# A change to a kernel

A Trainium2 kernel in raw Bass. Each change is traced through the code before it is run; then its result is given, and at the end why.

## The inputs

From the reference program:

~~~python
D_MODEL = 1024
BATCH = 1
SEQ = 256
DEPTH = 2
N_MIXERS = 2
N_GDN_LAYERS = (DEPTH + 1) // 2
N_SB_LAYERS = DEPTH // 2
GDN_HEAD_DIM = 128
GDN_QK_HEADS = D_MODEL // 128
GDN_V_HEADS = 2 * GDN_QK_HEADS
GDN_KEY_DIM = GDN_QK_HEADS * GDN_HEAD_DIM
GDN_VAL_DIM = GDN_V_HEADS * GDN_HEAD_DIM
GDN_CONV_K = 4
GDN_CONV_DIM = 2 * GDN_KEY_DIM + GDN_VAL_DIM
GDN_IN_DIM = GDN_CONV_DIM + GDN_VAL_DIM + 2 * GDN_V_HEADS
GDN_CHUNK = 64
SB_HEAD_DIM = 128
SB_HEADS = D_MODEL // SB_HEAD_DIM
SB_DIM = SB_HEADS * SB_HEAD_DIM
SB_BLOCK = 128
FF_DIM = 7 * D_MODEL // 2
N_EXPERTS = 8
TOP_K = 2
DEEPNORM_ALPHA = (2.0 * DEPTH) ** 0.25
DEEPNORM_BETA = (8.0 * DEPTH) ** -0.25
LN_EPS = 1e-5
RMS_EPS = 1e-6
kernel_name = 'hybrid_gdn_stickbreak_moe_deepnorm'
~~~

The reference program's inputs, by name, type and shape:

~~~text
x: float32 [1, 256, 1024]
gdn_w_in: float32 [1, 1024, 6176]
gdn_conv_w: float32 [1, 4, 4096]
gdn_a_log: float32 [1, 16]
gdn_dt_bias: float32 [1, 16]
gdn_norm_w: float32 [1, 128]
gdn_w_out: float32 [1, 2048, 1024]
sb_w_in: float32 [1, 1024, 3072]
sb_w_out: float32 [1, 1024, 1024]
ffn_w_gate: float32 [1, 1024, 3584]
ffn_w_up: float32 [1, 1024, 3584]
ffn_w_down: float32 [1, 3584, 1024]
moe_router: float32 [1, 1024, 8]
moe_w_gate: float32 [1, 8, 1024, 3584]
moe_w_up: float32 [1, 8, 1024, 3584]
moe_w_down: float32 [1, 8, 3584, 1024]
ln_g: float32 [2, 2, 1024]
ln_b: float32 [2, 2, 1024]
~~~

## The kernel

This version passes the check below. Parts that the changes do not touch are left out, as marked.

~~~python
from contextlib import ExitStack
import concourse.bass as bass
from concourse import mybir
ALU = mybir.AluOpType
ACT = mybir.ActivationFunctionType
AX_X = mybir.AxisListType.X
F32 = mybir.dt.float32
F32R = mybir.dt.float32r
I32 = mybir.dt.int32
ds = bass.ds
P = 128
SEQ = 256
NT = SEQ // P
D = 1024
KD = D // P
QK = 8
# ... lines 17 to 26 left out
NE = 8
# ... lines 28 to 36 left out
GRAW = 4
# ... lines 38 to 51 left out
CHUNKS = [("k", 0), ("k", 1), ("q", 0), ("q", 1), ("z", 0), ("z", 1), ("v", 0), ("v", 1), ("v", 2), ("v", 3), ("z", 2), ("z", 3)]
CHUNK_COL = {"q": 0, "k": QK * P, "v": 2 * QK * P, "z": Z0}
CHUNK_BANK = [0, 2, 0, 2, 0, 2, 0, 2, 0, 2, 0, 0]
CONVS = [c for c, (kind, _) in enumerate(CHUNKS) if kind != "z"]
# ... lines 56 to 62 left out
    def __init__(self, sem, names, lead=False):
        self.sem = sem
# ... lines 65 to 67 left out
    def after(self, name, turn=0):
        return turn * len(self.names) + self.names.index(name) + 1 + self.lead
def hybrid_trunk(nc, x, gdn_w_in, gdn_conv_w, gdn_a_log, gdn_dt_bias, gdn_norm_w, gdn_w_out,
                 sb_w_in, sb_w_out, ffn_w_gate, ffn_w_up, ffn_w_down,
                 moe_router, moe_w_gate, moe_w_up, moe_w_down, ln_g, ln_b, out):
    with ExitStack() as ctx:
        def sb(name, shape, dt=F32, where=ctx):
            return where.enter_context(nc.sbuf_tensor(name, shape, dt))
        def sem(name):
            return ctx.enter_context(nc.semaphore(name))
# ... lines 78 to 86 left out
        rw = sb("rw", [P, KD, NE])
        rwh = sb("rwh", [P, KD, NE], F32R)
        rwl = sb("rwl", [P, KD, NE], F32R)
# ... lines 90 to 94 left out
        ps = ctx.enter_context(nc.psum_tensor("ps", [P, 8, 512], F32))
# ... lines 96 to 104 left out
        xT0h = sb("xT0h", [P, KD, SEQ], F32R, pa)
        xT0l = sb("xT0l", [P, KD, SEQ], F32R, pa)
# ... lines 107 to 117 left out
        ssqk, sk, ssqq = (sb(n, [P, NT, QK], F32, gdn) for n in ("ssqk", "sk", "ssqq"))
# ... lines 119 to 178 left out
        before = sb("before", [P, NE, NE], F32, fm)
# ... lines 180 to 188 left out
        fm.close()
        by_slot = nc.dram_tensor("by_slot", (ROUNDS * P, D), F32, kind="Internal").ap()
# ... lines 191 to 196 stand in the diff
        tokens_done = sem("tokens_done")
        x_in = [sem(f"x_in{t}") for t in range(NT)]
# ... lines 199 to 203 left out
        gdn_in = [sem(f"gdn_in{i}") for i in range(GRAW)]
# ... lines 205 to 210 left out
        kt_done, ktok_done, ksq_done, den_done = (sem(n) for n in ("kt_done", "ktok_done", "ksq_done", "den_done"))
        seg_done, segsum_done, kk_done, exp_done, mask_done, lower_done = (
            sem(n) for n in ("seg_done", "segsum_done", "kk_done", "exp_done", "mask_done", "lower_done"))
        kq_done, attn_done, qt_done, qsq_done, qe_done = (sem(n) for n in ("kq_done", "attn_done", "qt_done", "qsq_done",
# ... lines 215 to 241 left out
        R_act = Stages(sem("R_act"), ["rwh", "ex"])
        R_dve = Stages(sem("R_dve"), ["rwl", "z", "bf", "ba", "lgT", "lg", "m1", "eq1", "ca", "i1", "oh1", "l2",
# ... lines 244 to 254 left out
        def unit_hi(j):
            s = j % DEEP if j >= U_MOE else j % SPLIT
            return w_hi[:, s, :] if s < SPLIT else w_hi_more[:, s - SPLIT, :]
        def unit_lo(j):
            s = j % DEEP if j >= U_MOE else j % SPLIT
            return w_lo[:, s, :] if s < SPLIT else w_lo_more[:, s - SPLIT, :]
        def units(j, turn=0):
            return j + 6 * turn + 1 + CREDIT
        def raw_slot(j):
            return raw[:, (j - U_FFN + GRAW) % RAW if j >= U_FFN else j % GRAW, :]
# ... lines 265 to 270 left out
        def _(sp):
            def load(j, turn, src, k):
                sp.wait_ge(lo_done, units(j - (RAW if j >= U_FFN else GRAW), turn))
                sp.dma_start(raw_slot(j).rearrange("p (k n) -> p k n", k=k), src).then_inc(raw_sem(j), 16)
# ... lines 275 to 347 left out
            sp.wait_ge(R_dve.sem, R_dve.after("ni"))
# ... lines 349 to 353 left out
            for j in (U_MOE, U_MOE + 1):
                sp.wait_ge(lo_done, units(j - RAW, FC * n))
                sp.dma_start(raw_slot(j)[:, 0:NE], moe_router[0, 0:P, :]).then_inc(raw_sem(j), 16)
# ... lines 357 to 361 left out
        def _(pool):
# ... lines 363 to 407 left out
            for j in range(SUB - 1):
# ... lines 409 to 418 left out
                nc.gpsimd.tensor_tensor(rest, rest, tmp, ALU.subtract).then_inc(sub_step, 1)
# ... lines 420 to 435 left out
            pool.wait_ge(R_dve.sem, R_dve.after("si"))
            for k in range(TOPK):
                for t in range(NT):
                    at = bass.IndirectOffsetOnAxis(ap=sloti[:, k * NT + t:k * NT + t + 1], axis=0)
                    nc.gpsimd.indirect_dma_start(out=by_slot, out_offset=at, in_=X[:, t, :], in_offset=None)\
                      .then_inc(sent, 16)
            pool.wait_ge(R_dve.sem, R_dve.after("p2"))
            for k in range(TOPK):
                for t in range(NT):
                    at = bass.IndirectOffsetOnAxis(ap=sloti[:, k * NT + t:k * NT + t + 1], axis=0)
                    nc.gpsimd.indirect_dma_start(out=meta_by_slot, out_offset=at, in_=metas[:, k, t, :], in_offset=None)\
                      .then_inc(meta_sent, 16)
            nc.gpsimd.iota(tokens[:], pattern=[[1, SEQ]], base=1, channel_multiplier=0,
                           allow_small_or_imprecise_dtypes=True).then_inc(tokens_done, 1)
# ... lines 450 to 455 stand in the diff
            act.dma_start(baw, gdn_w_in[0, :, BA0:BA0 + 32].rearrange("(k p) n -> p k n", p=P)).then_inc(small_in, 16)
            act.dma_start(cwr, gdn_conv_w[0].rearrange("j (c p) -> (j c) p", p=P)).then_inc(small_in, 16)
# ... lines 458 to 460 left out
            act.dma_start(rw[:], moe_router[0].rearrange("(k p) n -> p k n", p=P)).then_inc(small_in, 16)
            def hi(j, turn=0):
                act.wait_ge(raw_sem(j), raw_count(j, turn))
                if j < U_MOE + SPLIT and isinstance(turn, int) and turn == 0:
                    act.wait_ge(unit_used, units(j - SPLIT))
                elif j < U_MOE + DEEP and isinstance(turn, int) and turn == 0:
                    act.wait_ge(T_pe.sem, T_pe.after("o1"))
                else:
                    act.wait_ge(unit_used, units(j - (DEEP if j >= U_MOE else SPLIT), turn))
                nc.scalar.activation(unit_hi(j), raw_slot(j), ACT.Copy).then_inc(hi_done, 1)
            def transposed(k, t, th, banks):
                for half in range(2):
                    act.wait_ge(xt_pe, 4 * k + 2 * t + half + 1)
                    nc.scalar.activation(th[:, 4 * half:4 * half + 4, t * P:(t + 1) * P],
                                         ps[:, banks[t] + half, :].rearrange("p (k s) -> p k s", s=P),
                                         ACT.Copy).then_inc(xt_hi, 1)
            def layer_norm(k, th=None, banks=None):
                nc.scalar.activation(warm[:, k], rw[:, 0, 0:1], ACT.Sqrt, scale=0.0)
# ... lines 479 to 486 left out
            for t in range(NT):
                transposed(0, t, xT0h, (4, 6))
            def first_tap(n):
                c = CONVS[n]
                kind, i = CHUNKS[c]
                tile, bank = CHUNK_COL[kind] // P + 4 * i, CHUNK_BANK[c]
                cacc = cacc_qk[:, n % 2] if n < 4 else cacc_v[n % 2]
                act.wait_ge(S_dve.sem, S_dve.after("cw"))
                act.wait_ge(unit_used, units(2 * c + 1))
                if n == 4:
                    act.wait_ge(qt_done, 4)
                elif n > 5:
                    act.wait_ge(vt_done, n - 5)
                for m in range(4):
                    last = nc.scalar.activation(cacc[:, m, :], ps[:, bank + m // 2, (m % 2) * SEQ:(m % 2 + 1) * SEQ], ACT.Copy,
                                                scale=cw[:, 3 * 32 + tile + m:3 * 32 + tile + m + 1])
                last.then_inc(tap_done, 1)
            def conv_silu(n):
                kind, i = CHUNKS[CONVS[n]]
                act.wait_ge(conv_done, 12 * (n + 1))
                if kind == "v":
                    nc.scalar.activation(cacc_v[n % 2], cacc_v[n % 2], ACT.Silu).then_inc(silu_done, 1)
                else:
                    dst = (kT if kind == "k" else qT)[:, :, 4 * i:4 * i + 4, :].rearrange("p t m d -> p m t d")
                    nc.scalar.activation(dst, cacc_qk[:, n % 2].rearrange("p m (t d) -> p m t d", d=P), ACT.Silu)\
                      .then_inc(silu_done, 1)
            def gate(i):
                c = ZS[i]
                act.wait_ge(unit_used, units(2 * c + 1))
                if i == 2:
                    act.wait_ge(u64_done, 4)
                nc.scalar.activation(zs[i // 2][:, :, (i % 2) * 512:(i % 2) * 512 + 512],
                                     ps[:, CHUNK_BANK[c]:CHUNK_BANK[c] + 2, :], ACT.Silu).then_inc(z_done, 1)
            def squares(done, count, bank, dst, t, h0, sem_, before):
                act.wait_ge(done, count)
                act.wait_ge(sem_, before)
                for h in range(4):
                    last = nc.scalar.activation(square[:, h * P:(h + 1) * P], ps[:, bank, h * P:(h + 1) * P], ACT.Square,
                                                accum_out=dst[:, t, h0 + h:h0 + h + 1])
                last.then_inc(sem_, 1)
            def decay(p):
                t, half = PASSES[p]
                for s, gr in enumerate((2 * half, 2 * half + 1)):
# ... lines 530 to 552 stand in the diff
            nc.scalar.activation(axdt[:], xdt[:], ACT.Abs).then_inc(S_act.sem, 1)
            act.wait_ge(S_act.sem, S_act.after("ax"))
            nc.scalar.activation(axdt[:], axdt[:], ACT.Exp, scale=-1.0).then_inc(S_act.sem, 1)
# ... lines 556 to 595 stand in the diff
            act.wait_ge(x32_done, 1)
# ... lines 597 to 606 stand in the diff
            act.wait_ge(t11_b, 1)
            nc.scalar.activation(t11[bb, :, 0:SUB], ps[bb, 4:6, :].rearrange("p b (h c) -> p (b h) c", c=SUB), ACT.Copy)\
              .then_inc(t11_w, 1)
            hi(21)
            def level64(src, dst, i, **kw):
                return nc.scalar.activation(dst, ps[src, 4 + i, :].rearrange("p (h c) -> p h c", c=64), ACT.Copy, **kw)
# ... lines 613 to 616 left out
            first_tap(7)
# ... lines 618 to 621 left out
            conv_silu(7)
            hi(23)
            def w0_out(gr):
# ... lines 625 to 627 left out
                nc.scalar.activation(ab[:, gr % 2, 0], ps[:, 4 + gr, :], ACT.Copy).then_inc(w0s_done, 1)
            def state_out(gr):
                act.wait_ge(S_done, gr + 1)
                nc.scalar.activation(ab[:, gr % 2, 1], ps[:, 4 + gr, :], ACT.Copy).then_inc(Ss_done, 1)
            def q1_out(gr):
                act.wait_ge(QS_done, gr + 1)
                act.wait_ge(r_done, gr + 1)
                for h in range(HPG):
                    last = nc.scalar.activation(vh[:, gr, 1, h, :], ps[:, 2 + gr % 2, h * P:(h + 1) * P], ACT.Copy,
                                                scale=eg1[:, HPG * gr + h:HPG * gr + h + 1])
                last.then_inc(q1_done, 1)
            def w1_out(gr):
                act.wait_ge(w1_done, gr + 1)
                nc.scalar.activation(ab[:, gr % 2, 1], ps[:, 4 + gr, :], ACT.Copy).then_inc(w1s_done, 1)
# ... lines 642 to 653 left out
            def out_hi(c):
                act.wait_ge(ot_done, c + 1)
                if c > 3:
                    act.wait_ge(unit_used, units(U_OUT + c - 4))
# ... lines 658 to 711 left out
            def silu(S, n, gate, hs, banks):
                act.wait_ge(unit_used, gate)
                act.wait_ge(S["t"], n + 1)
                nc.scalar.activation(hs[:], ps[:, banks, :], ACT.Silu).then_inc(S["s"], 1)
            def hidden(S, n, hTh, banks):
                act.wait_ge(S["t"], n + 2)
                nc.scalar.activation(hTh[:].rearrange("p t m d -> p t (m d)"), ps[:, banks, :], ACT.Copy).then_inc(S["hh"], 1)
# ... lines 719 to 740 left out
            def chunk(c, bank, i):
                act.wait_ge(unit_used, units(U_SBIN + 2 * c + 1, i))
                nc.scalar.activation(qkv[:, :, i * 1536 + c * 512:i * 1536 + c * 512 + 512], ps[:, bank:bank + 2, :],
                                     ACT.Copy).then_inc(B_act.sem, 1)
# ... lines 745 to 793 left out
            act.wait_ge(R_dve.sem, R_dve.after("df"))
            nc.scalar.activation(rs["ex"][:], rs["df"][:], ACT.Exp).then_inc(R_act.sem, 1)
            def expert_rows(r):
                for half in range(2):
                    act.wait_ge(K_pe.sem, K_pe.after(f"x{half}", r))
                    nc.scalar.activation(xeh[:, 4 * half:4 * half + 4, :].rearrange("p k s -> p (k s)"), ps[:, half, :],
                                         ACT.Copy).then_inc(K_act.sem, 1)
            def output_hi(r):
                act.wait_ge(scattered, r + 1)
                act.wait_ge(unit_used, units(U_MOE + 5, FC * r + FC - 1))
                nc.scalar.activation(Yh[:], ps[:, 2:4, :].rearrange("p b n -> p (b n)"), ACT.Copy,
                                     scale=meta[:, ds(r, 1), 0:1].rearrange("p a b -> p (a b)")).then_inc(yh_done, 1)
            def chunk(n, gate, turn, before_silu=None, ahead=False):
# ... lines 807 to 813 left out
                silu(moe, n, gate, hs1, slice(0, 1))
# ... lines 815 to 817 left out
            def round_(r, before_silu=None, ahead=False):
                chunk(FC * r, units(U_MOE + 1, FC * r), FC * r, before_silu, ahead)
                with act.Fori(1, FC) as c:
                    chunk(FC * r + c, units(U_MOE - 1, FC * r + c), FC * r + c)
# ... lines 822 to 825 left out
            act.wait_ge(R_dve.sem, R_dve.after("ni"))
# ... lines 827 to 832 left out
        def _(pe):
            pe.sem_inc(unit_used, CREDIT)
            pe.sem_inc(scattered, 1)
            for S in (dense, moe):
                pe.sem_inc(S["t"], 1)
            def split3(o, lh, ll, rh, rl, start, stop):
# ... lines 839 to 844 stand in the diff
                    o = ps[:, bank + m // 2, (m % 2) * SEQ:(m % 2 + 1) * SEQ]
                    for k in range(4):
                        kk, w = half * 4 + k, slice(k * 512 + m * P, k * 512 + m * P + P)
                        nc.tensor.matmul(o, unit_hi(j)[:, w], xh[:, kk, :], start=kk == 0 and m % 2 == 0, stop=False,
                                         skip_group_check=True)
                        nc.tensor.matmul(o, unit_hi(j)[:, w], xl[:, kk, :], start=False, stop=False, skip_group_check=True)
                        last = nc.tensor.matmul(o, unit_lo(j)[:, w], xh[:, kk, :], start=False, stop=kk == KD - 1,
                                                skip_group_check=True)
                last.then_inc(unit_used, 1)
            def wide_tile(j, half, bank, t, xh, xl):
                for k in range(4):
                    kk, w = half * 4 + k, slice(k * 512, (k + 1) * 512)
                    last = split3(ps[:, bank, :], xh[:, kk, t * P:(t + 1) * P], xl[:, kk, t * P:(t + 1) * P],
                                  unit_hi(j)[:, w], unit_lo(j)[:, w], kk == 0, kk == KD - 1)
                return last
            def wide(j, turn, half, banks, xh, xl):
                pe.wait_ge(lo_done, units(j, turn))
                for t, bank in enumerate(banks):
                    last = wide_tile(j, half, bank, t, xh, xl)
                return last.then_inc(unit_used, 1)
            def wide_first(j, k, banks, xh, xl, before=None):
                for t, bank in enumerate(banks):
                    if before:
                        before(t)
                    for half in range(2):
                        pe.wait_ge(xt_lo, 4 * k + 2 * t + half + 1)
                        if t == 0:
                            pe.wait_ge(lo_done, units(j + half))
                        last = wide_tile(j + half, half, bank, t, xh, xl)
                        if t == NT - 1:
                            last.then_inc(unit_used, 1)
            def deep(j, turn, banks, lhs, start, stop, final=False):
                pe.wait_ge(lo_done, units(j, turn))
                for t, bank in enumerate(banks):
                    for half in range(2):
                        for k in range(2):
                            w = slice(k * D + half * 512, k * D + half * 512 + 512)
                            lh, ll = lhs(t, k)
                            last = split3(ps[:, bank + half, :], lh, ll, unit_hi(j)[:, w], unit_lo(j)[:, w],
# ... lines 884 to 886 left out
                return last.then_inc(unit_used, 1)
# ... lines 888 to 894 left out
            def transpose_normalized(k, banks):
                return lambda t: transpose_x(banks, t, ln_dve[k].sem, ln_dve[k].after(f"b{t}"))
            pe.wait_ge(cst_step, CST_IDENT)
            for t in range(NT):
                transpose_x((4, 6), t, x_in[t], 16)
            def unit(j):
                c, half = j // 2, j % 2
                bank = CHUNK_BANK[c]
                kind, i = CHUNKS[c]
                if half == 0:
                    n = CONVS.index(c) if kind != "z" else None
                    if 2 <= c < 6:
                        pe.wait_ge(conv_done, 12 * (c - 1))
                    elif 6 <= c < 8:
                        pe.wait_ge(z_done, c - 5)
                    elif 8 <= c < 11:
                        pe.wait_ge(vh_done, 2 * (c - 7))
                    elif c == 11:
# ... lines 913 to 919 stand in the diff
            def k_to_tokens(i):
                pe.wait_ge(silu_done, i + 1)
                for t in range(NT):
                    for h in range(4):
                        last = nc.tensor.transpose(ps[:, 4 + 2 * i + t, h * P:(h + 1) * P], kT[:, t, 4 * i + h, :], IDENT)
                    last.then_inc(kt_done, 1)
            def lower(p):
                t, half = PASSES[p]
                for s, gr in enumerate((2 * half, 2 * half + 1)):
                    n = 2 * p + s
                    pe.wait_ge(seg_done, n + 1)
                    if p == 0:
                        pe.wait_ge(ktok_done, 1)
                        pe.wait_ge(ksq_done, NT)
# ... lines 934 to 939 left out
                elif p == 1:
# ... lines 941 to 947 left out
            def v_to_tokens(gr):
                bank = CHUNK_BANK[6 + gr]
                pe.wait_ge(silu_done, 4 + gr + 1)
                for t in range(NT):
                    for h in range(HPG):
                        last = nc.tensor.transpose(ps[:, bank + t, h * P:(h + 1) * P], cacc_v[gr % 2][:, h, t * P:(t + 1) * P],
                                                   IDENT)
                last.then_inc(vt_done, 1)
            for j in range(2):
                unit(j)
# ... lines 958 to 960 left out
            for k in range(KD):
# ... lines 962 to 974 stand in the diff
            pe.wait_ge(cst_step, CST)
            unit(6)
            pe.wait_ge(S_dve.sem, S_dve.after("g"))
            pe.wait_ge(ksq_done, 2 * NT)
            nc.tensor.matmul(ps[:, 7, 0:VH], LE, g[:, 1, :], start=True, stop=True)
            nc.tensor.matmul(ps[:, 7, VH:2 * VH], GT, g[:, 0, :], start=True, stop=True).then_inc(S_pe.sem, 1)
            lower(0)
            unit(7)
            lower(1)
            unit(8)
            lower(2)
            unit(9)
            lower(3)
            unit(10)
            unit(11)
            pe.wait_ge(silu_done, 4)
            pe.wait_ge(exp_done, 2 * len(PASSES))
            for p, (t, half) in enumerate(PASSES):
# ... lines 993 to 996 left out
                                            start=True, stop=True)
# ... lines 998 to 1012 stand in the diff
            pe.wait_ge(unpacked, 1)
            pe.wait_ge(qsq_done, 4)
            for p in range(2):
                up, down = slice(64 * p, 64 * p + SUB), slice(64 * p + SUB, 64 * p + 64)
                for h in heads:
# ... lines 1018 to 1025 stand in the diff
                pe.wait_ge(y32_done, 2)
                for h in heads:
# ... lines 1028 to 1042 stand in the diff
            low, high = slice(0, 64), slice(64, P)
            for h in heads:
                last = nc.tensor.matmul(at(4, high, h, 64), tt[low, h, high], t11[low, h, :], start=True, stop=True,
# ... lines 1046 to 1052 stand in the diff
                last = nc.tensor.matmul(at(4, low, h, 64), t11[high, h, :], tt[high, h, high], start=True, stop=True,
# ... lines 1054 to 1061 stand in the diff
                return last
            def per_pair(bank, lhs, rhs):
# ... lines 1064 to 1106 left out
            def project_out(u):
                pe.wait_ge(otl_done, u + 1)
                if u == 0:
                    pe.wait_ge(z_done, 4)
                    pe.wait_ge(o1_done, 2)
                deep(U_OUT + u, 0, (0, 4), lambda t, k: (oTh[:, u % 4, k, t * P:(t + 1) * P], oTl[:, u % 4, k, t * P:(t + 1) * P]),
                     u == 0, u == OUT_UNITS - 1, u == OUT_UNITS - 1)
            w0(0)
            unit(22)
            state(0)
            w0(1)
            unit(23)
# ... lines 1119 to 1199 left out
            def scores(grp):
                pe.wait_ge(T_act.sem, T_act.after(f"q{grp}"))
                pe.wait_ge(T_dve.sem, T_dve.after(f"k{grp}"))
                for h in range(4):
                    bank = 4 * grp + h
                    nc.tensor.matmul(ps[:, bank, 0:SEQ], kTs[:, grp, h, 0:P], qTs[:, grp, h, :], start=True, stop=False,
                                     skip_group_check=True)
# ... lines 1207 to 1222 left out
            for grp in range(2):
                pe.wait_ge(T_dve.sem, T_dve.after(f"mb{grp}"))
                for h in range(4):
                    bank = 4 * grp + h
                    nc.tensor.matmul(ps[:, bank, 0:SEQ], NGE, spl[:, grp, h, 0:SEQ], start=False, stop=False,
                                     skip_group_check=True)
                    nc.tensor.matmul(ps[:, bank, P:SEQ], NONES, spl[:, grp, h, SEQ:384], start=False, stop=False,
                                     skip_group_check=True)
                    last = nc.tensor.matmul(ps[:, bank, SEQ:384], NGE, spl[:, grp, h, SEQ:384], start=False, stop=True,
                                            skip_group_check=True)
                last.then_inc(T_pe.sem, 1)
            for grp in range(2):
                pe.wait_ge(T_dve.sem, T_dve.after(f"nb{grp}"))
                for h in range(4):
                    c = 2 * D + (4 * grp + h) * P
                    bank = 4 * grp + h
                    nc.tensor.matmul(ps[:, bank, 0:SEQ], qkv[:, 0, c:c + P], spl[:, grp, h, 0:SEQ], start=True, stop=False,
                                     skip_group_check=True)
# ... lines 1241 to 1250 left out
            pe.wait_ge(R_dve.sem, R_dve.after("rwl"))
# ... lines 1252 to 1255 left out
            pe.wait_ge(R_dve.sem, R_dve.after("lgT"))
# ... lines 1257 to 1259 left out
            pe.wait_ge(R_dve.sem, R_dve.after("mask"))
# ... lines 1261 to 1274 left out
            def scatter(r):
                pe.wait_ge(back_done, r + 1)
                pe.wait_ge(yl_done, r + 1)
                for t in range(NT):
                    for half in range(2):
                        w = slice(half * 512, half * 512 + 512)
                        o = ps[:, 4 + 2 * t + half, :]
                        nc.tensor.matmul(o, back[:, t * P:(t + 1) * P], Yh[:, w], start=False, stop=False,
                                         skip_group_check=True)
                        last = nc.tensor.matmul(o, back[:, t * P:(t + 1) * P], Yl[:, w], start=False, stop=False,
                                                skip_group_check=True)
# ... lines 1286 to 1323 left out
            pe.wait_ge(R_dve.sem, R_dve.after("mask"))
# ... lines 1325 to 1327 left out
            pe.wait_ge(R_dve.sem, R_dve.after("ni"))
# ... lines 1329 to 1333 left out
        def _(dve):
            V = nc.vector
            dve.sem_inc(lo_done, CREDIT)
            for S in (dense, moe):
                dve.sem_inc(S["h"], 1)
                dve.sem_inc(S["hl"], 1)
            def lo(j, turn=0):
                dve.wait_ge(hi_done, j + 6 * turn + 1)
                V.tensor_tensor(unit_lo(j), raw_slot(j), unit_hi(j).bitcast(F32),
                                ALU.subtract).then_inc(lo_done, 1)
            def transposed(k, t, th, tl, banks):
                for half in range(2):
                    dve.wait_ge(xt_hi, 4 * k + 2 * t + half + 1)
                    v = (slice(None), slice(4 * half, 4 * half + 4), slice(t * P, (t + 1) * P))
                    V.tensor_tensor(tl[v], ps[:, banks[t] + half, :].rearrange("p (k s) -> p k s", s=P),
                                    th[v].bitcast(F32), ALU.subtract).then_inc(xt_lo, 1)
            def layer_norm(k, y_banks, y_unit, th=None, tl=None, banks=None):
                L, A = ln_dve[k], ln_act[k]
                def residual(t):
# ... lines 1353 to 1356 left out
                    else:
                        dve.wait_ge(unit_used, units(y_unit))
# ... lines 1359 to 1367 left out
                def scaled(t):
                    dve.wait_ge(A.sem, A.after(f"sd{t}"))
                    V.reciprocal(rstd[:, t], sdev[:, t]).then_inc(L.sem, 1)
                    V.scalar_tensor_tensor(out=X[:, t], in0=X[:, t], scalar=mv[:, t, 0:1], in1=lnrow[:, 0, :],
                                           op0=ALU.subtract, op1=ALU.mult).then_inc(L.sem, 1)
# ... lines 1373 to 1388 left out
            def convolve(n):
                c = CONVS[n]
                kind, i = CHUNKS[c]
                tile, bank = CHUNK_COL[kind] // P + 4 * i, CHUNK_BANK[c]
                cacc = cacc_qk[:, n % 2] if n < 4 else cacc_v[n % 2]
                for s, j in ((1, 2), (2, 1), (3, 0)):
                    for m in range(4):
                        src = ps[:, bank + m // 2, (m % 2) * SEQ:(m % 2 + 1) * SEQ]
                        w = cw[:, j * 32 + tile + m:j * 32 + tile + m + 1]
                        if s == 1:
                            dve.wait_ge(tap_done, n + 1)
                        else:
                            dve.wait_ge(conv_done, 12 * n + 4 * (s - 2) + m + 1)
                        V.scalar_tensor_tensor(out=cacc[:, m, s:], in0=src[:, 0:SEQ - s], scalar=w, in1=cacc[:, m, s:],
                                               op0=ALU.mult, op1=ALU.add).then_inc(conv_done, 1)
            def k_tokens(i):
                dve.wait_ge(ksq_done, NT * i + 1)
                V.tensor_copy(ktok[:, 4 * i:4 * i + 4, :].rearrange("p h d -> p (h d)"), ps[:, 4 + 2 * i, :])\
                 .then_inc(ktok_done, 1)
            def denominators(half):
                dve.wait_ge(ksq_done, NT * (half + 1))
                k, v = slice(4 * half, 4 * half + 4), slice(8 * half, 8 * half + 8)
                V.tensor_scalar(den[:, :, v].rearrange("p t (h r) -> p t h r", r=2),
                                ssqk[:, :, k].unsqueeze(3).broadcast_to([P, NT, 4, 2]), RMS_EPS, None, ALU.add)\
                 .then_inc(den_done, 1)
                dve.wait_ge(den_done, 3 * half + 1)
                V.tensor_tensor(den[:, :, v], den[:, :, v], onepeb[:, :, v], ALU.mult).then_inc(den_done, 1)
                dve.wait_ge(den_done, 3 * half + 2)
                V.reciprocal(cc[:, :, v], den[:, :, v]).then_inc(den_done, 1)
# ... lines 1418 to 1421 left out
            def lower(p):
                t, half = PASSES[p]
                for s in range(2):
                    gr = group(t, 2 * half + s)
                    dve.wait_ge(kk_done, p + 1)
                    dve.wait_ge(mask_done, 2 * (2 * p + s) + 2)
                    V.tensor_tensor(by_pair(tt[:, gr, :]), by_pair(et[:, gr, :]),
                                    pairs(ps[:, 6 + p % 2, 2 * s * P:2 * (s + 1) * P]), ALU.mult).then_inc(lower_done, 1)
            def attention(p):
                t, half = PASSES[p]
                dve.wait_ge(kq_done, p + 1)
                for s in range(2):
                    gr = group(t, 2 * half + s)
                    V.tensor_tensor(by_pair(et[:, gr, :]), by_pair(et[:, gr, :]),
                                    pairs(ps[:, 4 + p, 2 * s * P:2 * (s + 1) * P]), ALU.mult).then_inc(attn_done, 1)
            def v_scaled(gr):
                bank = CHUNK_BANK[6 + gr]
                dve.wait_ge(S_act.sem, S_act.after("sk"))
                dve.wait_ge(vt_done, gr + 1)
                for t in range(NT):
# ... lines 1442 to 1518 stand in the diff
            V.transpose(out=ttc.rearrange("p h i -> p i h"), in_=inv).then_inc(unpacked, 1)
            v_scaled(1)
            dd = slice(96, P)
            dve.wait_ge(x32_done, 2)
# ... lines 1523 to 1531 stand in the diff
            low, high = slice(0, 64), slice(64, P)
            def level64(src, i):
# ... lines 1534 to 1537 left out
            convolve(7)
# ... lines 1539 to 1542 left out
            v_scaled(3)
# ... lines 1544 to 1585 left out
            def out_lo(c):
                dve.wait_ge(oth_done, c + 1)
                V.tensor_tensor(oTl[:, c % 4].rearrange("p a b -> p (a b)"), ps[:, (2, 6)[c % 2], :],
                                oTh[:, c % 4].rearrange("p a b -> p (a b)").bitcast(F32), ALU.subtract).then_inc(otl_done, 1)
# ... lines 1590 to 1633 left out
            def hidden(S, n, up, hs, banks):
                dve.wait_ge(unit_used, up)
                dve.wait_ge(S["s"], n + 2)
                V.tensor_tensor(hs[:], hs[:], ps[:, banks, :], ALU.mult).then_inc(S["h"], 1)
            def hidden_lo(S, n, hTh, hTl, banks):
                dve.wait_ge(S["hh"], n + 2)
                V.tensor_tensor(hTl[:].rearrange("p t m d -> p t (m d)"), ps[:, banks, :],
                                hTh[:].rearrange("p t m d -> p t (m d)").bitcast(F32), ALU.subtract).then_inc(S["hl"], 1)
# ... lines 1642 to 1691 left out
            for grp in range(2):
                dve.wait_ge(T_act.sem, T_act.after(f"oh{grp}"))
                V.tensor_tensor(aTl[:, 4 * grp:4 * grp + 4, :], ps[:, 4 * grp:4 * grp + 4, 0:SEQ],
                                aTh[:, 4 * grp:4 * grp + 4, :].bitcast(F32), ALU.subtract).then_inc(T_dve.sem, 1)
# ... lines 1696 to 1698 left out
            def step(name, ins):
                ins.then_inc(R_dve.sem, 1)
                dve.wait_ge(R_dve.sem, R_dve.after(name))
# ... lines 1702 to 1746 left out
            dve.wait_ge(R_act.sem, R_act.after("ex"))
# ... lines 1748 to 1767 left out
            def output_lo(r):
# ... lines 1769 to 1772 left out
                V.scalar_tensor_tensor(out=Yl[:], in0=ps[:, 2:4, :].rearrange("p b n -> p (b n)"),
                                       scalar=meta[:, ds(r, 1), 0:1].rearrange("p a b -> p (a b)"), in1=Yh[:].bitcast(F32),
                                       op0=ALU.mult, op1=ALU.subtract).then_inc(yl_done, 1)
# ... lines 1776 to 1820 left out
~~~

## The check

Each version is built for the chip and then run in the instruction-level simulator with its race detector on. The run must end, and the outputs must be finite and agree with the reference within bounds. A version can fail by a data race, a semaphore race, a deadlock, NaN or inf, wrong values, a read of memory that it has not written, or a refusal by the build. The simulator fills memory that was never written with NaN and refuses most reads of bytes that still belong to an earlier tile. The race detector takes semaphore waits and drains, with what follows from them, as order. Queue order serves between TensorE's matmuls and transposes, except in the row-tile case below; on another engine it does not order a compute instruction's write after an earlier compute instruction's read, whatever the distance. It also counts as data races, when nothing orders them, two engines on one PSUM bank and 32-partition quadrant, reads included; two matmuls from different row tiles of one tiling mode into one bank and quadrant; and two Pool instructions in which different Q7 cores both read or both write the same 16 partitions, the cores being counted from each operand's start partition. A wait on an engine's compute instruction covers its earlier compute instructions. Most reads of SBUF or PSUM bytes last written under another tensor's name are refused, padding included.

## Change 1, to the kernel above

~~~diff
--- before.py
+++ after.py
@@ -191,6 +191,7 @@
         meta_by_slot = nc.dram_tensor("meta_by_slot", (ROUNDS * P, 2), F32, kind="Internal").ap()
         raw_in = [sem(f"raw_in{i}") for i in range(RAW)]
         hi_done = sem("hi_done")
+        first_hi = sem("first_hi")
         lo_done = sem("lo_done")
         unit_used = sem("unit_used")
         zeroed, sent, meta_sent, meta_in, rows_sem = (sem(n) for n in ("zeroed", "sent", "meta_sent", "meta_in", "rows_sem"))
@@ -450,6 +451,7 @@
         @block.scalar
         def _(act):
             act.sem_inc(B_act.sem, B_act.lead)
+            act.sem_inc(hi_done, 1)
             for S in (dense, moe):
                 act.sem_inc(S["s"], 1)
                 act.sem_inc(S["hh"], 1)
@@ -530,23 +532,19 @@
                     act.wait_ge(segsum_done, 2 * p + s + 1)
                     nc.scalar.activation(et[:, group(t, gr), :].rearrange("p h d -> p (h d)"), ps[:, 4 + s, :], ACT.Exp)\
                       .then_inc(exp_done, 1)
-            hi(0)
+            act.wait_ge(gdn_in[0], 16)
+            for k in range(4):
+                nc.scalar.activation(unit_hi(0)[:, k * 512:k * 512 + 512], raw_slot(0)[:, k * 512:k * 512 + 512], ACT.Copy)\
+                  .then_inc(first_hi, 1)
             hi(1)
+            hi(2)
             act.wait_ge(small_in, SMALL)
             nc.scalar.activation(bah[:], baw, ACT.Copy).then_inc(S_act.sem, 1)
-            nc.scalar.activation(rwh[:], rw[:], ACT.Copy).then_inc(R_act.sem, 1)
-            hi(2)
             hi(3)
             first_tap(0)
             hi(4)
+            conv_silu(0)
             hi(5)
-            conv_silu(0)
-            first_tap(1)
-            hi(6)
-            for t in range(NT):
-                squares(kt_done, t + 1, 4 + t, ssqk, t, 0, ksq_done, t)
-            hi(7)
-            conv_silu(1)
             act.wait_ge(S_dve.sem, S_dve.after("ba"))
             nc.scalar.activation(onepeb[:], ba[:, :, 0:VH], ACT.Exp, scale=-1.0).then_inc(S_act.sem, 1)
             act.wait_ge(S_dve.sem, S_dve.after("xdt"))
@@ -556,40 +554,47 @@
             nc.scalar.activation(negA[:], negA[:], ACT.Exp).then_inc(S_act.sem, 1)
             act.wait_ge(S_act.sem, S_act.after("ex"))
             nc.scalar.activation(lsp[:], axdt[:], ACT.Ln, bias=1.0).then_inc(S_act.sem, 1)
-            hi(8)
+            first_tap(1)
+            for t in range(NT):
+                squares(kt_done, t + 1, 4 + t, ssqk, t, 0, ksq_done, t)
+            hi(6)
+            conv_silu(1)
+            hi(7)
             first_tap(2)
             for t in range(NT):
                 squares(kt_done, NT + t + 1, 6 + t, ssqk, t, 4, ksq_done, NT + t)
             act.wait_ge(S_pe.sem, S_pe.after("gl"))
             nc.scalar.activation(eg1[:], ps[:, 7, 0:VH], ACT.Exp).then_inc(S_act.sem, 1)
             nc.scalar.activation(kdec[:], ps[:, 7, VH:2 * VH], ACT.Exp).then_inc(S_act.sem, 1)
+            decay(0)
+            hi(8)
+            decay(1)
             hi(9)
-            decay(0)
+            decay(2)
+            decay(3)
             hi(10)
+            nc.scalar.activation(rwh[:], rw[:], ACT.Copy).then_inc(R_act.sem, 1)
+            conv_silu(2)
             first_tap(3)
-            decay(1)
-            hi(11)
-            decay(2)
-            hi(12)
-            decay(3)
             act.wait_ge(den_done, 6)
             nc.scalar.activation(sk[:], ssqk[:], ACT.Sqrt, bias=RMS_EPS).then_inc(S_act.sem, 1)
-            conv_silu(2)
+            hi(11)
             conv_silu(3)
             gate(0)
+            hi(12)
             hi(13)
+            gate(1)
             hi(14)
-            gate(1)
+            first_tap(4)
             hi(15)
+            conv_silu(4)
+            hi(16)
+            first_tap(5)
             for p, (t, half) in enumerate(PASSES):
                 squares(qt_done, p + 1, 4 + p, ssqq, t, 4 * half, qsq_done, p)
-            first_tap(4)
-            hi(16)
-            conv_silu(4)
             hi(17)
-            first_tap(5)
+            conv_silu(5)
             hi(18)
-            conv_silu(5)
             bb = slice(SUB, 2 * SUB)
             act.wait_ge(unpacked, 1)
             nc.scalar.activation(t11[bb, :, bb], t11[bb, :, 0:SUB], ACT.Copy).then_inc(t11_b, 1)
@@ -597,10 +602,10 @@
             nc.scalar.activation(y32[bb].rearrange("p h c -> p (h c)"), ps[bb, 4:6, :].rearrange("p b n -> p (b n)"), ACT.Copy,
                                  scale=-1.0).then_inc(y32_done, 1)
             hi(19)
+            first_tap(6)
             act.wait_ge(u32_done, 1)
             nc.scalar.activation(tt[0:SUB, :, bb], ps[0:SUB, 4:6, :].rearrange("p b (h c) -> p (b h) c", c=SUB), ACT.Copy)\
               .then_inc(t32_done, 1)
-            first_tap(6)
             hi(20)
             conv_silu(6)
             act.wait_ge(w_done, 1)
@@ -839,6 +844,21 @@
                 nc.tensor.matmul(o, lh, rh, start=start, stop=False, skip_group_check=True)
                 nc.tensor.matmul(o, lh, rl, start=False, stop=False, skip_group_check=True)
                 return nc.tensor.matmul(o, ll, rh, start=False, stop=stop, skip_group_check=True)
+            def stationary_first(bank, xh, xl):
+                def at(m):
+                    return ps[:, bank + m // 2, (m % 2) * SEQ:(m % 2 + 1) * SEQ]
+                for k in range(4):
+                    pe.wait_ge(first_hi, k + 1)
+                    for m in range(4):
+                        w = unit_hi(0)[:, k * 512 + m * P:k * 512 + m * P + P]
+                        nc.tensor.matmul(at(m), w, xh[:, k, :], start=k == 0 and m % 2 == 0, stop=False, skip_group_check=True)
+                        nc.tensor.matmul(at(m), w, xl[:, k, :], start=False, stop=False, skip_group_check=True)
+                pe.wait_ge(lo_done, units(0))
+                for m in range(4):
+                    for k in range(4):
+                        last = nc.tensor.matmul(at(m), unit_lo(0)[:, k * 512 + m * P:k * 512 + m * P + P], xh[:, k, :],
+                                                start=False, stop=False, skip_group_check=True)
+                last.then_inc(unit_used, 1)
             def stationary(j, half, bank, xh, xl):
                 pe.wait_ge(lo_done, units(j))
                 for m in range(4):
@@ -913,7 +933,9 @@
                         pe.wait_ge(z_done, 3)
                 if j < 2:
                     pe.wait_ge(xt_lo, 3 + j)
-                if kind == "z":
+                if j == 0:
+                    stationary_first(bank, xT0h, xT0l)
+                elif kind == "z":
                     wide(j, 0, half, (bank, bank + 1), xT0h, xT0l)
                 else:
                     stationary(j, half, bank, xT0h, xT0l)
@@ -962,13 +984,13 @@
                 last = split3(ps[0:32, 6, 0:SEQ], bah[:, k, :], bal[:, k, :], xT0h[:, k, :], xT0l[:, k, :], k == 0, k == KD - 1)
             last.then_inc(S_pe.sem, 1)
             unit(2)
-            unit(3)
             pe.wait_ge(S_dve.sem, S_dve.after("baT"))
             for t in range(NT):
                 last = nc.tensor.transpose(ps[:, 7, t * 32:t * 32 + 32], baT[:, t * P:(t + 1) * P], IDENT[0:32, 0:32])
             last.then_inc(S_pe.sem, 1)
+            unit(3)
+            k_to_tokens(0)
             unit(4)
-            k_to_tokens(0)
             unit(5)
             pe.wait_ge(S_dve.sem, S_dve.after("ba"))
             k_to_tokens(1)
@@ -998,15 +1020,17 @@
                 last.then_inc(kq_done, 1)
             unit(12)
             unit(13)
+            unit(14)
+            unit(15)
+            v_to_tokens(0)
             for p, (t, half) in enumerate(PASSES):
                 pe.wait_ge(attn_done, 2 * p + 2)
                 for h in range(4):
                     last = nc.tensor.transpose(ps[:, 4 + p, h * P:(h + 1) * P], qT[:, t, 4 * half + h, :], IDENT)
                 last.then_inc(qt_done, 1)
-            unit(14)
-            v_to_tokens(0)
-            unit(15)
             unit(16)
+            unit(17)
+            v_to_tokens(1)
             heads = range(NT * VH)
             def at(bank, rows, h, w):
                 return ps[rows, bank + h * w // 512, h * w % 512:h * w % 512 + w]
@@ -1018,8 +1042,7 @@
                     last = nc.tensor.matmul(at(4 + 2 * p, down, h, SUB), tt[up, h, down], t11[up, h, 0:SUB], start=True,
                                             stop=True, skip_group_check=True)
                 last.then_inc(x32_done, 1)
-            v_to_tokens(1)
-            unit(17)
+            unit(18)
             pe.wait_ge(unpacked, 2)
             for p in range(2):
                 up, down = slice(64 * p, 64 * p + SUB), slice(64 * p + SUB, 64 * p + 64)
@@ -1028,15 +1051,15 @@
                     last = nc.tensor.matmul(at(4 + 2 * p, up, h, SUB), y32[down, h, :], ttc[down, h, :], start=True, stop=True,
                                             skip_group_check=True)
                 last.then_inc(u32_done, 1)
-            unit(18)
+            unit(19)
+            v_to_tokens(2)
             pe.wait_ge(t32_done, 2)
             down = slice(SUB, 64)
             for h in heads:
                 last = nc.tensor.matmul(at(4, down, h, SUB), ttc[down, h, :], y32[down, h, :], start=True, stop=True,
                                         skip_group_check=True)
             last.then_inc(w_done, 1)
-            v_to_tokens(2)
-            unit(19)
+            unit(20)
             pe.wait_ge(t11_zero, 1)
             pe.wait_ge(t11_w, 1)
             pe.wait_ge(diag_done, 4)
@@ -1046,7 +1069,8 @@
                                         skip_group_check=True)
                 if h % 8 == 7:
                     last.then_inc(x64_done, 1)
-            unit(20)
+            unit(21)
+            v_to_tokens(3)
             for h in heads:
                 if h % 8 == 0:
                     pe.wait_ge(y64_done, 4)
@@ -1054,8 +1078,6 @@
                                         skip_group_check=True)
                 if h % 8 == 7:
                     last.then_inc(u64_done, 1)
-            v_to_tokens(3)
-            unit(21)
             def per_head(bank, lhs, rhs):
                 for h in range(HPG):
                     last = nc.tensor.matmul(ps[:, bank, h * P:(h + 1) * P], lhs(h), rhs(h), start=True, stop=True)
@@ -1442,77 +1464,78 @@
                     V.tensor_tensor(by_pair(vh[:, gr, t]), by_pair(ps[:, bank + t, :].rearrange("p (h d) -> p h d", d=P)),
                                     sk[:, t, QPG * gr:QPG * gr + QPG].unsqueeze(2).unsqueeze(3)
                                     .broadcast_to([P, QPG, 2, P]), ALU.mult).then_inc(vh_done, 1)
+            dve.wait_ge(first_hi, 4)
             lo(0)
             lo(1)
+            lo(2)
             dve.wait_ge(S_act.sem, S_act.after("bah"))
             V.tensor_tensor(bal[:], baw, bah[:].bitcast(F32), ALU.subtract).then_inc(S_dve.sem, 1)
-            dve.wait_ge(R_act.sem, R_act.after("rwh"))
-            V.tensor_tensor(rwl[:], rw[:], rwh[:].bitcast(F32), ALU.subtract).then_inc(R_dve.sem, 1)
-            lo(2)
             dve.wait_ge(S_pe.sem, S_pe.after("cw"))
             V.tensor_copy(cw[:], ps[:, 5, 0:P]).then_inc(S_dve.sem, 1)
-            lo(3)
             dve.wait_ge(S_pe.sem, S_pe.after("baT"))
             V.tensor_copy(baT, ps[0:32, 6, 0:SEQ]).then_inc(S_dve.sem, 1)
+            lo(3)
             convolve(0)
             lo(4)
-            lo(5)
             dve.wait_ge(S_pe.sem, S_pe.after("ba"))
             V.tensor_copy(ba[:].rearrange("p t n -> p (t n)"), ps[:, 7, 0:64]).then_inc(S_dve.sem, 1)
             dve.wait_ge(S_dve.sem, S_dve.after("ba"))
             V.tensor_tensor(xdt[:], ba[:, :, VH:2 * VH], dtb[:].unsqueeze(1).broadcast_to([P, NT, VH]), ALU.add)\
              .then_inc(S_dve.sem, 1)
-            convolve(1)
-            lo(6)
-            k_tokens(0)
+            lo(5)
             dve.wait_ge(S_act.sem, S_act.after("eb"))
             V.tensor_scalar(onepeb[:], onepeb[:], 1.0, None, ALU.add).then_inc(S_dve.sem, 1)
-            lo(7)
             dve.wait_ge(S_act.sem, S_act.after("ln"))
             V.scalar_tensor_tensor(out=xdt[:], in0=xdt[:], scalar=0.0, in1=lsp[:], op0=ALU.max, op1=ALU.add)\
              .then_inc(S_dve.sem, 1)
             dve.wait_ge(S_dve.sem, S_dve.after("sp"))
             V.scalar_tensor_tensor(out=g[:], in0=xdt[:], scalar=-1.0, in1=negA[:].unsqueeze(1).broadcast_to([P, NT, VH]),
                                    op0=ALU.mult, op1=ALU.mult).then_inc(S_dve.sem, 1)
+            convolve(1)
+            k_tokens(0)
             denominators(0)
+            lo(6)
+            lo(7)
             k_tokens(1)
-            lo(8)
+            denominators(1)
             convolve(2)
-            denominators(1)
             dve.wait_ge(S_act.sem, S_act.after("kd"))
             V.tensor_scalar(neg1[:], eg1[:], -1.0, None, ALU.mult).then_inc(S_dve.sem, 1)
             dve.wait_ge(den_done, 6)
             V.tensor_tensor(kdec[:], kdec[:], cc[:, 0, :], ALU.mult).then_inc(S_dve.sem, 1)
+            lo(8)
+            lower(0)
             lo(9)
-            lower(0)
+            lower(1)
+            convolve(3)
             lo(10)
-            convolve(3)
-            lower(1)
+            lower(2)
+            lower(3)
             lo(11)
-            lower(2)
-            lo(12)
-            lower(3)
             dve.wait_ge(silu_done, 4)
             dve.wait_ge(lower_done, 2 * len(PASSES))
             for q in range(4):
                 b = slice(SUB * q, SUB * q + SUB)
                 V.transpose(out=blocks[b], in_=tt[b, :, b].rearrange("p h i -> p i h")).then_inc(packed, 1)
+            lo(12)
+            attention(0)
+            attention(1)
             lo(13)
-            attention(0)
-            lo(14)
-            attention(1)
-            lo(15)
             attention(2)
             attention(3)
+            lo(14)
             convolve(4)
+            lo(15)
             lo(16)
+            v_scaled(0)
+            convolve(5)
+            lo(17)
             dve.wait_ge(qsq_done, 4)
             V.tensor_scalar(qe[:].rearrange("p t (h r) -> p t h r", r=2), ssqq[:].unsqueeze(3).broadcast_to([P, NT, QK, 2]),
                             P * RMS_EPS, P * RMS_EPS * RMS_EPS, ALU.mult, ALU.add).then_inc(qe_done, 1)
-            v_scaled(0)
-            lo(17)
-            convolve(5)
             lo(18)
+            dve.wait_ge(R_act.sem, R_act.after("rwh"))
+            V.tensor_tensor(rwl[:], rw[:], rwh[:].bitcast(F32), ALU.subtract).then_inc(R_dve.sem, 1)
             dve.wait_ge(sub_step, 2 * (SUB - 1))
             V.transpose(out=t11[:, :, 0:SUB].rearrange("p h c -> p c h"), in_=inv.rearrange("p i c -> p c i"))\
              .then_inc(unpacked, 1)
@@ -1523,9 +1546,9 @@
             V.tensor_scalar(y32[dd].rearrange("p h c -> p (h c)"), ps[dd, 6:8, :].rearrange("p b n -> p (b n)"), -1.0, None,
                             ALU.mult).then_inc(y32_done, 1)
             lo(19)
+            convolve(6)
             dve.wait_ge(u32_done, 2)
             V.tensor_copy(tt[64:96, :, dd], ps[64:96, 6:8, :].rearrange("p b (h c) -> p (b h) c", c=SUB)).then_inc(t32_done, 1)
-            convolve(6)
             lo(20)
             v_scaled(2)
             lo(21)
~~~

### Trace

1. Hunks, in order.
- `first_hi` semaphore added. ACT gains `act.sem_inc(hi_done, 1)` at its start.
- ACT: `hi(0)` becomes four 512-column copies raw_slot(0) → unit_hi(0), each incrementing `first_hi`. Then `rwh`, `conv_silu(0..5)`, `first_tap(1..6)`, `squares`, `decay`, `gate` and the `hi(j)` calls are reordered.
- PE: `stationary_first` is added for unit 0 (PSUM banks 0 and 1).
- PE: the ba transposes move before `unit(3)`. `k_to_tokens(0)` moves before `unit(4)`.
- PE: `unit(14)`, `unit(15)` and `v_to_tokens(0)` move before the q transposes that increment `qt_done`. Later units and `v_to_tokens(1..3)` move forward.
- DVE: gains a wait on `first_hi`. `lo`, `convolve`, `denominators`, `lower`, `attention`, `v_scaled` and `rwl` are reordered.

2. Does the new `hi_done` credit break `lo(0)` or `lo(1)`? `lo(j)` waits `hi_done >= j+1`. The credit gives 1, standing in for the removed `hi(0)`. `lo(0)` is also preceded by `dve.wait_ge(first_hi, 4)`, so all four pieces have landed. `lo(1)` needs 2, meaning the credit plus `hi(1)`. Every increment comes from ACT and the count lines up.

3. Is the accumulation in `stationary_first` sound? For k=0: m=0 starts bank 0, m=1 finds clear bits in columns 256-511 and overwrites, m=2 starts bank 1, m=3 overwrites. For k=1..3 everything adds. The lo pass adds with `start=False`. The Trainium skill's PSUM page states this rule: `first_mm` clears the bits of the whole bank, and later matmuls overwrite where the bit is clear. No start occurs after a partial sum in either bank, so the sums stay intact. The data is ordered by `first_hi` k+1, `xt_lo` 3 and `lo_done` units(0).

4. Do the staged semaphores keep their order? ACT's S_act order remains bah, eb, the abs/exp steps, ln, eg1, kdec, sk. DVE's S_dve order remains bal, cw, baT, ba, xdt, onepeb, sp, g. `rwh` remains ahead of `ex` on R_act, and `rwl` is still the first printed step on R_dve. These agree.

5. Is `cacc_qk` overwritten too early by `first_tap(2)`? It writes slot 0, which `conv_silu(0)` reads on the same engine, so a wait is needed. `first_tap(2)` waits for unit 5. On PE, `k_to_tokens(0)` waits `silu_done` 1 and now precedes `unit(4)`, hence unit 5. `first_tap(3)` waits unit 7, and `k_to_tokens(1)`, waiting `silu_done` 2, precedes `unit(6)`. Both are covered.

6. Do the banks that `k_to_tokens` fills still have a reader? For i=0, banks 4 and 5: bank 5 was read by the cw copy. `silu_done` 1 follows `first_tap(0)`, which waits for S_dve "cw". For i=1, banks 6 and 7: PE waits for S_dve "ba", which follows the baT copy. Ordered.

7. Does the early part make progress? ACT issues hi(3), first_tap(0), hi(4), conv_silu(0). DVE reaches `convolve(0)` after lo(3), and PE has unit(0) and unit(1) done. ACT then needs "ba": DVE lo(4) uses hi(4), already issued, and PE transposes ba after unit(2). Further on, `decay(2)` and `decay(3)` precede hi(10). PE's `lower(3)` needs unit(9), whose lo(9) needs only hi(9). Part of `lower` is left out, so its inner waits are not judged. `unit(10)` waits `conv_done` 48, from `convolve(3)` before `lo(10)`; its tap follows hi(10), with no cycle among the printed waits.

8. Now the middle: ACT issues hi(13), gate(1), hi(14), `first_tap(4)`, hi(15), `conv_silu(4)`, hi(16). `first_tap(4)` has n == 4 and c = 6, so it waits for unit 13 and then `act.wait_ge(qt_done, 4)`. Who raises `qt_done`? The PE loop over PASSES: `last.then_inc(qt_done, 1)` once per pass. In the new order that loop stands after:
`unit(14)`, `unit(15)`, `v_to_tokens(0)`.
The question is whether PE can get through those three.

9. `unit(14)`: c=7, kind v, `pe.wait_ge(z_done, 2)` from gate(1), before `first_tap(4)`, so it is available. Its `stationary` waits `lo_done` units(14); DVE's lo(14) needs hi(14), also issued before `first_tap(4)`. PE passes.

10. `unit(15)`: `stationary` waits `lo_done` units(15). On DVE, `lo(15)` stands after `convolve(4)`, which waits `tap_done` 5, the increment of `first_tap(4)`. Independently, `lo(15)` needs `hi_done` 16, the increment of `hi(15)`, which ACT issues after `first_tap(4)`. `first_tap(4)` itself waits `qt_done` 4, which PE raises only after `unit(15)`. The cycle is: ACT at qt_done, DVE at tap_done, PE at lo_done.

11. Could credit loosen it? `CREDIT` goes into `lo_done` and into `units()` alike, so it cancels. No printed line credits `qt_done`, and `squares(qt_done, p + 1, ...)` counts it from zero. A second edge closes the same knot: `v_to_tokens(0)` waits `silu_done` 5, and the fifth increment is `conv_silu(4)`, after `first_tap(4)` and its convolution. So even past `unit(15)`, PE would stop before the q transposes.

12. Does the old order show why the wait was satisfiable? There the q transposes followed `unit(13)` directly and needed only `attn_done` 8, which DVE produced before `convolve(4)`. The move past `unit(15)` and `v_to_tokens(0)` reverses that; `first_tap`'s wait is not changed by any hunk.

13. Remaining places: the shifted `v_to_tokens(1..3)` and the inverse levels lie after the stuck point on PE, so they are never reached.

14. Weighing: the cycle among PE (`unit(15)`), ACT (`first_tap(4)`) and DVE (`convolve(4)`) holds on every schedule, since each is a blocking wait in one in-order stream. No earlier race was found in the printed lines; left-out waits in `lower` remain a small uncertainty. The forecast is a run that stops for ever at that point.

Verdict before the run: it deadlocks (chance of passing: 2 in 100).

### Result

The version deadlocked.

~~~text
DeadlockException: Deadlock detected!
simulate(): machine quiescent with 57 timeline(s) still parked — deadlock:
  core 0 I-107: parked on SemWait { wait: SyncWait { sync_type: semaphore, id: 108, ant_name: Some("lo_done"), wait_mode: sem_ge_imm, wait_value: Some(22), wait_reg: None }, receive_overhead_ns: 0 }
  core 0 I-1103: parked on SemWait { wait: SyncWait { sync_type: semaphore, id: 150, ant_name: Some("qt_done"), wait_mode: sem_ge_imm, wait_value: Some(4), wait_reg: None }, receive_overhead_ns: 8 }
  core 0 I-2636: parked on SemWait { wait: SyncWait { sync_type: semaphore, id: 108, ant_name: Some("lo_done"), wait_mode: sem_ge_imm, wait_value: Some(22), wait_reg: None }, receive_overhead_ns: 29 }
[cut]
~~~

## Trying a fix

Step 10's cycle: I-1103 is `first_tap(4)` at `qt_done` 4; `lo_done` 22 is `units(15)`, likely PE at I-2636 and SP at I-107; the rest is cut. The q transposes must precede `unit(15)`. Likewise, `v_to_tokens(3)` precedes `u64_done`, on which left-out lines before `conv_silu(7)` likely wait.

~~~diff
--- before.py
+++ after.py
@@ -1022,6 +1022,4 @@
             unit(13)
             unit(14)
-            unit(15)
-            v_to_tokens(0)
             for p, (t, half) in enumerate(PASSES):
                 pe.wait_ge(attn_done, 2 * p + 2)
@@ -1029,4 +1027,6 @@
                     last = nc.tensor.transpose(ps[:, 4 + p, h * P:(h + 1) * P], qT[:, t, 4 * half + h, :], IDENT)
                 last.then_inc(qt_done, 1)
+            unit(15)
+            v_to_tokens(0)
             unit(16)
             unit(17)
@@ -1071,5 +1071,4 @@
                     last.then_inc(x64_done, 1)
             unit(21)
-            v_to_tokens(3)
             for h in heads:
                 if h % 8 == 0:
@@ -1079,4 +1078,5 @@
                 if h % 8 == 7:
                     last.then_inc(u64_done, 1)
+            v_to_tokens(3)
             def per_head(bank, lhs, rhs):
                 for h in range(HPG):
~~~

All four `attention` calls precede `lo(14)`, so PE can raise `qt_done` after `unit(14)` without `first_tap(4)`. ACT then issues `hi(15)`, and `unit(15)` and `v_to_tokens(0)` follow. Moving `v_to_tokens(3)` behind the `u64_done` loop restores its old relation to that level, while `unit(21)` stays early. Counts and banks are unchanged. The risk is a race in the reordered early part, or a left-out wait, that the deadlock hid. Chance of passing: 83 in 100.

The patched version passed the check.

The pass confirms that the patch cures the fault (not run on a chip). It gives up `unit(15)` and `v_to_tokens(0)` ahead of the q transposes. "must precede `unit(15)`" holds only for this order of the ACT and DVE streams. With `hi(15)` ahead of `first_tap(4)` and `lo(15)` ahead of `convolve(4)`, as before change 1, the printed waits would let `unit(15)` stay in front; `v_to_tokens(0)` would still have to follow the q transposes, because it waits for `conv_silu(4)`. The `v_to_tokens(3)` edit guessed at left-out lines, gives up that move too, and was not tested alone.

## Why change 1 failed

The rule is in the code: each engine's stream is in order and its waits block, so an increment must not stand behind a wait that depends on it. Before change 1 the q transposes followed `unit(13)` and waited only for `attn_done` 8, which DVE raised before `convolve(4)`. A chip would hang too: the Trainium skill's page on debugging hangs names an unsatisfiable set of semaphore waits as a cause.

The trace in hindsight. Steps 8 to 10 decided the case, and they hold. The result confirms the waits on `qt_done` and `lo_done`; the DVE wait is not in the printed part of the message. Step 11's doubt about credit is settled: `qt_done` 4 was never reached. Its second edge, `v_to_tokens(0)` behind `conv_silu(4)`, agrees with the code but was not reached in the failing run. Step 7 rested on the left-out lines of PE's `lower`; the run did get past that part. Its "needs only `hi(9)`" is too narrow: on DVE `lo(9)` also stands behind the waits of `lower(0)`, from which no cycle followed. Step 13 left the later moves unjudged; in the patched version they ran clean, with `v_to_tokens(3)` put back behind the `u64_done` loop.

To carry over. When instructions are moved ahead of the ones that raise a semaphore, follow each wait of the moved instructions back through the other engines' streams. Check that no producer stands behind a wait on that same semaphore for a count that the overtaken instructions must raise.
